# A change to a kernel

A Trainium2 kernel in raw Bass. Each change is traced through the code before it is run; then its result is given, and at the end why.

## The inputs

From the reference program:

~~~python
D_MODEL = 1024
BATCH = 1
SEQ = 512
DEPTH = 2
GLA_HEADS = 4
GLA_DK = 64
GLA_DV = 128
GLA_RANK = 16
GLA_TAU = 16.0
GLA_CHUNK = 64
DIFF_HEADS = 4
DIFF_DH = 64
DIFF_DV = 2 * DIFF_DH
Q_BLOCK = 128
A_QK = GLA_HEADS * GLA_DK
A_V = GLA_HEADS * GLA_DV
B_QK = DIFF_HEADS * 2 * DIFF_DH
B_V = DIFF_HEADS * DIFF_DV
EVEN_IN = 2 * A_QK + 2 * A_V + GLA_RANK + 2 * B_QK + B_V
EVEN_MIX = A_V + B_V
DIL_PATTERNS = ((128, 1), (512, 4), (2048, 16))
DIL_GROUPS = 3
DIL_HEADS = 4
DIL_DH = 128
ODD_IN = DIL_GROUPS * 3 * DIL_HEADS * DIL_DH
ODD_MIX = DIL_HEADS * DIL_DH
D_FF = 2816
CONV_W = 3
EPS = 1e-6
N_EVEN = (DEPTH + 1) // 2
N_ODD = DEPTH // 2
GRID_W = 64
CTX_LEN = 256
HEAD_DIM = 64
ATTN_WIDTH = D_MODEL // 2
N_Q_HEADS = ATTN_WIDTH // HEAD_DIM
N_KV_HEADS = 2
Q_GROUP = N_Q_HEADS // N_KV_HEADS
KV_WIDTH = N_KV_HEADS * HEAD_DIM
ATTN_SCALE = HEAD_DIM ** -0.5
ROPE_THETA = 10000.0
POOL_WINDOWS = (2, 4, 8, 16)
POOL_WIDTH = D_MODEL - ATTN_WIDTH
CHUNK = 128
N_MOD = 9
def setup_inputs(seed=0):
    out = dict(first_inputs(seed))
    for name, value in second_inputs(seed + 1).items():
        if name != "x":
            out[name + "_2"] = value
    return out
def setup_inputs(seed=0):
    import zlib
    import numpy as np
    out = dict(_drawn_inputs(seed))
    spreads = {}
    factors = {'norm_ffn': 2.999,
     'ev_b_a': 2.961,
     'ev_gla_gain': 6.311,
     'ev_dq_gain': 4.566,
     'ev_dk_gain': 4.969,
     'ev_lq1': 6.184,
     'ev_lk1': 8.0,
     'ev_diff_gain': 4.793,
     'od_q_gain': 8.0,
     'od_k_gain': 8.0,
     'ffn_conv_b': 6.192,
     'ctx_2': 8.0,
     'c_ctx_2': 4.253,
     'b_mod_2': 5.589,
     'norm_g_2': 3.245,
     'qk_norm_g_2': 8.0,
     'pool_scale_2': 8.0,
     'v_norm_g_2': 21.575,
     'b_sp_2': 31.081,
     'ev_lq2': 8.0,
     'ev_lk2': 8.0}
    for name, (base, spread) in spreads.items():
        noise = np.random.default_rng([zlib.crc32(name.encode()), seed]).standard_normal(out[name].shape)
        drawn = base * np.exp(spread * noise) if base else spread * noise
        out[name] = __import__('jax').numpy.asarray(drawn.astype(out[name].dtype))
    for name, factor in factors.items():
        out[name] = (out[name] * factor).astype(out[name].dtype)
    return out
~~~

## The kernel

This version passes the check below. Parts that the changes do not touch are left out, as marked.

~~~python
from contextlib import ExitStack
import numpy as np
import concourse.bass as bass
from concourse import mybir
F32 = mybir.dt.float32
F32R = mybir.dt.float32r
U32 = mybir.dt.uint32
ALU = mybir.AluOpType
ACT = mybir.ActivationFunctionType
AX_X = mybir.AxisListType.X
P = 128
D = 1024
DC = D // P
S = 512
TT = S // P
CTX = 256
FF = 2816
FC = FF // P
SLAB = 2048
WPOOL = 512
GROUPS = [(0, 8), (8, 16), (16, FC)]
EPS = 1e-6
N_MOD = 9
DIL = (1, 4, 16)
POOL_WINDOWS = (2, 4, 8, 16)
PLAN = {}
_n = 0
for _name, _k in [("even_in", 13), ("even_out", 4), ("conv0", 34), ("odd_in0", 9), ("odd_in1", 9), ("odd_out", 4),
                  ("conv1", 34), ("ctx_ffn", 34), ("ffn00", 34), ("a_in", 5), ("ctx_kv", 1),
                  ("a_out", 4), ("ffn01", 34), ("ffn10", 34), ("c_in", 8), ("c_out", 4), ("ffn11", 34)]:
    PLAN[_name] = (_n, _k)
    _n += _k
NSLAB = _n
NORM_ROUND = {"mix0": None, "cffn0": ("even", 0), "mix1": ("conv0", 2), "cffn1": ("odd", 0), "ctx0": None,
              "m00": ("conv1", 2), "ctx1": ("ctx_ffn", 2), "m01": ("ffn00", 2), "m02": ("a", 0), "m10": ("ffn01", 2),
              "m11": ("ffn10", 2), "m12": ("c", 0)}
NORM = {n: i for i, n in enumerate(NORM_ROUND)}
HALVED = {"cffn0": ("even_out", 0, "conv0"), "mix1": ("conv0", 30, "odd_in0"), "cffn1": ("odd_out", 0, "conv1"),
          "m01": ("ffn00", 30, "a_in"), "m02": ("a_out", 0, "ffn01"), "m10": ("ffn01", 30, "ffn10"),
          "m11": ("ffn10", 30, "c_in"), "m12": ("c_out", 0, "ffn11")}
EXTRA = {}
for _name, (_last, _i, _next) in HALVED.items():
    assert PLAN[_next][0] == PLAN[_last][0] + _i + 4
# ... lines 44 to 49 stand in the diff
        else [(c, 0, TOKENS[n]) for c in range(8)] for n in NORM}
UNITS = {n: [(c, a, a + HS) for a in range(0, TOKENS[n], HS) for c in range(8)] for n in NORM}
SQ_AT, SUM_AT, STAT_AT = {}, {}, {}
_a = _b = _c = 0
for _name in NORM:
    SQ_AT[_name], SUM_AT[_name], STAT_AT[_name] = _a, _b, _c
    _a, _b, _c = _a + len(SUMS[_name]), _b + len(SUMS[_name]) - 1, _c + (2 if _name in HALVED else 1)
HALVED_ROUNDS = {NORM_ROUND[n] for n in HALVED}
HALVED_AT = {NORM_ROUND[n]: HALVED[n][:2] for n in HALVED}
ROUND, ROUND_BEFORE = {}, {}
_n, _prev = 0, None
for _name, _k in [("even", 1), ("conv0", 3), ("odd", 1), ("conv1", 3), ("ctx_ffn", 3), ("ffn00", 3), ("a", 1),
                  ("ffn01", 3), ("ffn10", 3), ("c", 1), ("ffn11", 3)]:
    for _j in range(_k):
        ROUND[_name, _j], ROUND_BEFORE[_name, _j] = _n, _prev
        _n, _prev = _n + (12 if (_name, _j) in HALVED_ROUNDS else 8), (_name, _j)
def written(r, c, first_half=False):
    return ROUND[r] + c + 1 + (4 if r in HALVED_ROUNDS and c >= 4 and not first_half else 0)
SPLIT = {}
_n = 0
for _name, _k in [("mix0", 16), ("even", 8), ("cffn0", 16), ("conv0", FC), ("mix1", 16), ("odd", 4), ("cffn1", 16),
                  ("conv1", FC), ("ctx0", 8), ("ctx_ffn", FC), ("m00", 16), ("ffn00", FC), ("m01", 16),
                  ("a", 8), ("m02", 16), ("ffn01", FC), ("m10", 16), ("ffn10", FC), ("m11", 16), ("c", 8), ("m12", 16),
                  ("ffn11", FC)]:
    SPLIT[_name] = (_n, _k)
    _n += _k
PC = {}
_n = 0
for _name, _k in [("eps", 1), ("norm_mix", 16), ("norm_ffn", 16), ("conv_w", 2 * 3 * 2 * FC), ("conv_b", 2 * 2 * FC),
                  ("norm_g", 48), ("b_mod", 144), ("b_a", 2), ("gla_gain", 1), ("dq_gain", 1), ("dk_gain", 1),
                  ("diff_gain", 1), ("lam4", 4), ("odq", 1), ("odk", 1), ("qkn", 2), ("pool_scale", 4),
                  ("v_norm", 8)]:
    PC[_name] = _n
    _n += _k
NPAR = _n
KC_IDENT, KC_M1024, KC_M128, KC_M64, KC_CAUSAL, KC_ONES = 0, 128, 256, 384, 512, 640
NKEEP = 768
KE_GLA, KE_SCAN, NEVEN = 0, 128, 640
KO_NEAR, KO_G1, KO_G2, NODD = 0, 2048, 2176, 2304
KA_ROT, KA_COS, KA_SIN, KA_CNT, NA = 0, 128, 640, 1152, 1152 + 2048
NEG = -1e30
SM_MAX, SM_SUM = 8, 12
LN_EXP_SET = 6
LAMBDA_INIT = 0.2
SILU_CH = {n: FC * i for i, n in enumerate(["conv0", "conv1", "ctx_ffn", "ffn00", "ffn01", "ffn10", "ffn11"])}
CONV_CH = {"conv0": 0, "conv1": FC}
MOD = {"conv0": (0, 0, 1, 0), "conv1": (0, FC, 1, 2 * FC), "ffn00": (0, 2 * FC, 2, 4 * FC),
       "ffn01": (0, 4 * FC, 2, 6 * FC), "ffn10": (16, 6 * FC, 2, 8 * FC)}
NBLOCK = 2 * N_MOD * DC
def build(nc, stream, mod_stream, c_rows, params, xT, ctxT, keep, k_even, k_odd, k_a, w_a2, pool_w, w_spT, b_sp, out):
    def ts(i, n):
        return bass.ts(i, n)
    with ExitStack() as es:
        def sb(name, shape, dt=F32):
# ... lines 104 to 109 stand in the diff
        raw = sb("raw", [P, 2, SLAB])
        whi = sb("whi", [P, 2, SLAB], F32R)
        wlo = sb("wlo", [P, 2, SLAB], F32R)
        stg = sb("stg", [P, 2, S])
        sq = sb("sq", [P, 2, S])
        ss = sb("ss", [P, S])
        rstd = sb("rstd", [P, 2, S])
        par = sb("par", [P, NPAR])
        kp = sb("kp", [P, NKEEP])
        modT = sb("modT", [P, 144, 2])
        modA = sb("modA", [P, 8, 8])
        gates = sb("gates", [P, 7, 8])
        ident_r = sb("ident_r", [P, P], F32R)
        causal_r = sb("causal_r", [P, P], F32R)
        small = sb("small", [P, 64])
        crow = sb("crow", [P, 2, D])
        mraw = sb("mraw", [P, 2, D])
        ident = kp[:, KC_IDENT:KC_IDENT + P]
        causal = kp[:, KC_CAUSAL:KC_CAUSAL + P]
        ones = kp[:, KC_ONES:KC_ONES + P]
        mean_of = {D: kp[:, KC_M1024:KC_M1024 + P], 128: kp[:, KC_M128:KC_M128 + P], 64: kp[:, KC_M64:KC_M64 + P]}
        def scope(tensors):
            made = []
            with ExitStack() as own:
# ... lines 134 to 145 stand in the diff
            ("aq", [P, 2, S]), ("ak", [P, 2, S]), ("sag", [P, 4, S]), ("bq", [P, 4, S]), ("bk", [P, 4, S]),
            ("av", [P, TT, S]), ("bv", [P, TT, S]), ("arT", [16, S]), ("wa2", [16, 256]), ("ke", [P, NEVEN]),
            ("gt", [P, 4, S]), ("decay", [P, 2, 8]), ("attm", [P, 2, S]), ("gb", [P, 2, S]), ("kk", [P, 2, S]),
            ("kkT", [P, 2, S]), ("gst", [P, 2, 7, P])])
        _, *dtmp = scope([("below", [P, 24 * S + S + 256 + NEVEN + 4 * S + 16 + 2 * S]),
                          ("dP", [P, 2, 2 * S]), ("dW", [P, 2, S]), ("dWT", [P, 2, S])])
        oq, okk, ov, ko, ko_r, oP, oW, oWT, oo = scope([
            ("oq", [P, 6, S]), ("okk", [P, 6, S]), ("ov", [P, 3, TT, 256]), ("ko", [P, NODD]), ("ko_r", [P, NODD], F32R),
            ("oP", [P, 2, 768]), ("oW", [P, 2, 768]), ("oWT", [P, 2, 768]), ("oo", [P, 4, S])])
        qa, kall, vall, pp, pa, pb, pd, ka, wpool, rot, aP, aW, aWT = scope([
            ("qa", [P, 4, S]), ("kall", [P, CTX + S]), ("vall", [P, 6, P]), ("pp", [P, 4, 16 + S]),
            ("pa", [P, 16 + S]), ("pb", [P, 16 + S]), ("pd", [P, 4, S]), ("ka", [P, NA]), ("wpool", [P, 4, P]),
            ("rot", [P, 2, S]), ("aP", [P, 2, 768]), ("aW", [P, 2, 768]), ("aWT", [P, 2, 768])])
        _, hc_hi, hc_lo = scope([("below_hc", [P, 26 * S + 224]), ("hc_hi", [P, DC, CTX], F32R),
                                 ("hc_lo", [P, DC, CTX], F32R)])
        u, vt, wsp, bsp, sv, vss = scope([
            ("u", [P, 8, S]), ("vt", [P, TT, D]), ("wsp", [P, 8, P]), ("bsp", [P, 8, P]), ("sv", [P, 2, S]),
            ("vss", [P, 16])])
        pairs = [es.enter_context(nc.psum_tensor(f"banks{i}", [P, 2, 512], F32)) for i in range(4)]
        flat = [p_[:].rearrange("p b n -> p (b n)") for p_ in pairs]
        bank = [pairs[i // 2][:, i % 2, :] for i in range(8)]
        acc = [[bank[0], bank[1]], [bank[2], bank[3]]]
        aux = bank[4:8]
        raw_loaded = [sem("raw_loaded0"), sem("raw_loaded1")]
        whi_done = sem("whi_done")
        wlo_done = sem("wlo_done")
        wlo_pool_done = sem("wlo_pool_done")
        slab_done = sem("slab_done")
        half_done = sem("half_done")
        stg_ready = sem("stg_ready")
        hi_done = sem("hi_done")
        lo_done = sem("lo_done")
        x_written = sem("x_written")
        x_loaded = sem("x_loaded")
        par_loaded = sem("par_loaded")
        stage_loaded = sem("stage_loaded")
        sq_ready = sem("sq_ready")
        sum_done = sem("sum_done")
        hc_hi_done = sem("hc_hi_done")
        hc_lo_done = sem("hc_lo_done")
        ctx_normed = sem("ctx_normed")
        stat_done = sem("stat_done")
        rstd_ready = sem("rstd_ready")
        dve_step = sem("dve_step")
        act_step = sem("act_step")
        pool_step = sem("pool_step")
        tap_done = sem("tap_done")
        center_done = sem("center_done")
        silu_done = sem("silu_done")
        ctx_loaded = sem("ctx_loaded")
        mod_loaded = [sem("mod_loaded0"), sem("mod_loaded1")]
        mod_col = sem("mod_col")
        crow_loaded = sem("crow_loaded")
        crow_ready = sem("crow_ready")
        small_ready = sem("small_ready")
        masks_ready = sem("masks_ready")
        stored = sem("stored")
        def att_sems(n):
            return {k: sem(f"{n}_{k}") for k in ("scores", "negmax", "probs", "weights", "turned", "copied", "mixed",
                                                 "taken")}
        def hn_sems(n):
            return {k: sem(f"{n}_{k}") for k in ("sq", "stat", "rstd", "out")}
        sem_diff, sem_odd, sem_a = att_sems("diff"), att_sems("odd"), att_sems("rope")
        hn = hn_sems("hn")
        HN = {}
        n = 0
        for name, k in [("qk", 8), ("gla", 4), ("diff", 4), ("odd0", 12), ("odd1", 12), ("a", 5), ("ctx", 1)]:
            HN[name] = (n, k)
            n += k
        gla = {k: sem(f"gla_{k}") for k in ("la", "abs", "b", "eb", "kk", "turned", "copied", "kv", "state", "att",
                                            "masked", "out", "taken", "lastdiff")}
        lam_sem = {k: sem(f"lam_{k}") for k in ("prod", "sum", "exp")}
        rope = {k: sem(f"rope_{k}") for k in ("rot", "done")}
        poolm = {k: sem(f"poolm_{k}") for k in ("diff", "mixed")}
        cmix = {k: sem(f"cmix_{k}") for k in ("ss", "rs", "v", "mixed", "sv")}
        DIFF_U = [(hd, t) for hd in range(4) for t in range(TT)]
        ODD_U = [(hh, r) for hh in range(2) for r in range(4)]
        A_U = [(hd, t) for hd in range(8) for t in range(TT)]
        def slab_of(name, i=0):
            return PLAN[name][0] + i
# ... lines 226 to 231 left out
        def w_hi(s):
            return xhi[:, EXTRA[s]] if s in EXTRA else whi[:, s % 2]
        def w_lo(s):
            return xlo[:, EXTRA[s]] if s in EXTRA else wlo[:, s % 2]
        nf, nmx = PC["norm_ffn"], PC["norm_mix"]
        PLAIN = {"mix0": nmx, "cffn0": nf, "mix1": nmx + 8, "cffn1": nf + 8}
        ADAPTED = {"ctx0": (0, 0, 1), "ctx1": (1, 24, 1), "m00": (2, 0, 0), "m01": (3, 24, 0), "m02": (4, 48, 0),
# ... lines 239 to 243 left out
        def norm_shift(norm, c):
            if norm in PLAIN:
                return None
            _, k, w = ADAPTED[norm]
# ... lines 248 to 254 left out
        def _(sp):
# ... lines 256 to 272 left out
            sp.dma_start(cx[:], ctxT.rearrange("(c p) t -> p c t", p=P)).then_inc(ctx_loaded, 16)
            loads(first, NSLAB)
            for c in range(DC):
                sp.wait_ge(x_written, written(("ffn11", 2), c))
                sp.dma_start(out[c * P:(c + 1) * P, :], x[:, c, :]).then_inc(stored, 16)
            sp.wait_ge(stored, 16 * DC)
        @block.tensor
        def _(pe):
# ... lines 281 to 308 left out
            def first_pair(norm, js0=(0, 1)):
# ... lines 310 to 313 left out
                for kc in range(DC):
                    unit_ready(norm, kc)
                    for i in range(2):
                        half_out(n0 + i, kc, DC, js[i], h_hi, h_lo, 0)
                    if norm in HALVED and kc == 4:
                        stat(norm, 1)
                for i in range(2):
                    for kc in range(DC):
                        if i == 0:
                            unit_ready(norm, 8 + kc)
                        last = half_out(n0 + i, kc, DC, js[i], h_hi, h_lo, HS)
                    last.then_inc(slab_done, 1)
            def halved(norm, a_hi, a_lo, K, split0):
# ... lines 327 to 334 left out
                for i in (2, 3):
# ... lines 336 to 341 left out
                    last.then_inc(slab_done, 1)
# ... lines 343 to 345 left out
            def slab_out(s, slot, a_hi, a_lo, K, T, js=(0, 1), split0=None):
# ... lines 347 to 357 left out
                last.then_inc(slab_done, 1)
            def slab_tokens(s, slot, tiles, col0=0, ncol=256):
                slab_split(s)
                for i, tok in enumerate(tiles):
                    o = acc[slot][i // 2][:, 256 * (i % 2):256 * (i % 2) + ncol]
                    for kc in range(DC):
# ... lines 364 to 368 left out
                        last = mm(o, a_h, w_l, start=False, stop=(kc == DC - 1))
                last.then_inc(slab_done, 1)
# ... lines 371 to 384 left out
            def ffn(name, T, split_h=None, lead=0, middle=None, early=None):
                s, n0 = slab_of(name), SPLIT[name][0]
                if not lead:
                    slabs(s, 2, h_hi, h_lo, DC, T, split0=split_h)
                if middle:
                    stat(middle, 0)
                slabs(s + 2, 6, h_hi, h_lo, DC, T)
                slabs(s + 8, 8, h_hi, h_lo, DC, T)
                slabs(s + 16, 4, mid_hi[:, 0], mid_lo[:, 0], 8, T, split0=n0)
                slabs(s + 20, 6, h_hi, h_lo, DC, T)
                slabs(s + 26, 4, mid_hi[:, 1], mid_lo[:, 1], 8, T, split0=n0 + 8)
                if early:
                    stat(early, 0)
            def last_round(name, T):
                slabs(slab_of(name, 30), 4, mid_hi[:, 0], mid_lo[:, 0], 6, T, split0=SPLIT[name][0] + 16)
            def last_halved(name, norm):
                halved(norm, mid_hi[:, 0], mid_lo[:, 0], 6, SPLIT[name][0] + 16)
# ... lines 402 to 440 left out
            slabs(s + 2, 4, h_hi, h_lo, DC, S)
            for i in range(6, 9):
                slab_out(s + i, (s + i) % 2, h_hi, h_lo, DC, S)
# ... lines 444 to 520 left out
            halved("cffn0", h_hi, h_lo, DC, SPLIT["even"][0])
            ffn("conv0", S, lead=2)
            last_halved("conv0", "mix1")
            for ps in range(2):
                s = slab_of(f"odd_in{ps}")
                for i in range(6):
                    if ps or i >= 2:
                        slab_out(s + i, (s + i) % 2, h_hi, h_lo, DC, S)
# ... lines 529 to 558 left out
            ffn("ctx_ffn", CTX, split_h=SPLIT["ctx0"][0], middle="m00")
            last_round("ctx_ffn", CTX)
# ... lines 561 to 567 left out
            for kc in range(DC):
# ... lines 569 to 572 left out
            for i in range(4):
                o = acc[slot][1][:, P * i:P * i + P]
                for kc in range(DC):
# ... lines 576 to 579 left out
            last.then_inc(slab_done, 1)
            pe.wait_ge(stage_loaded, 80)
            def rotate(i):
# ... lines 583 to 585 left out
                src = qa[:, i, :] if i < 4 else kall[:, CTX:]
# ... lines 587 to 590 left out
            slab_out(s + 3, (s + 3) % 2, h_hi, h_lo, DC, S)
# ... lines 592 to 594 left out
            slab_out(s + 4, (s + 4) % 2, h_hi, h_lo, DC, S)
# ... lines 596 to 599 left out
            for kc in range(DC):
                pe.wait_ge(hc_hi_done, kc + 1)
                pe.wait_ge(hc_lo_done, kc + 1)
                three(acc[slot][0][:, 0:CTX], w_tile(whi, slot, kc, 0), w_tile(wlo, slot, kc, 0), hc_hi[:, kc, :],
                      hc_lo[:, kc, :], kc == 0, kc == 7)
            for i in range(2):
                o = acc[slot][1][:, P * i:P * i + P]
                for kc in range(DC):
# ... lines 608 to 611 left out
            last.then_inc(slab_done, 1)
            head_stats("ctx", [0], 64, CTX)
# ... lines 614 to 637 left out
            halved("m02", h_hi, h_lo, DC, SPLIT["a"][0])
# ... lines 639 to 642 left out
            s = slab_of("c_in")
            for i in range(2, 4):
                slab_out(s + i, (s + i) % 2, h_hi, h_lo, DC, S)
# ... lines 646 to 656 left out
            halved("m12", h_hi, h_lo, DC, SPLIT["c"][0])
# ... lines 658 to 660 left out
        def _(act):
# ... lines 662 to 667 left out
            def split_next(s, i2=0):
                if s + 2 < NSLAB:
                    act.wait_ge(raw_loaded[s % 2], 16 * ((s + 2) // 2 + 1) + 8 * i2)
                    act.wait_ge(slab_done, s + 1 + i2)
# ... lines 672 to 777 left out
            def ffn(name, kind, T, layer, middle=None, early=None):
                s0, n0 = slab_of(name), SPLIT[name][0]
                def chunk(s, slot, c, i2, n, dst):
# ... lines 781 to 786 left out
                    act.wait_ge(slab_done, s + 1 + i2)
                    if kind == "conv":
# ... lines 789 to 791 left out
                        A(cg[:, b, 0:T], g, ACT.Identity, scale=par[:, bass.ds(wc + 2 * 2 * FC + c + i2, 1)],
                          bias=par[:, bass.ds(bc + c + i2, 1)]).then_inc(center_done, 1)
                        A(cv[:, b, 0:T], v, ACT.Identity, scale=par[:, bass.ds(wc + 2 * 2 * FC + FC + c + i2, 1)],
                          bias=par[:, bass.ds(bc + FC + c + i2, 1)]).then_inc(center_done, 1)
                    else:
                        act.wait_ge(stg_ready, n - 1 + i2)
                        A(sg[:, b, 0:T], g, ACT.Silu).then_inc(silu_done, 1)
# ... lines 799 to 801 left out
                    if kind == "conv":
                        act.wait_ge(tap_done, 4 * (CONV_CH[name] + c) + 2 + 4 * i2)
                        A(sg[:, b, 0:T], cg[:, b, 0:T], ACT.Silu).then_inc(silu_done, 1)
# ... lines 805 to 808 left out
                def up(s, c0, cnt, slot_mid, between=None):
                    assert (n0 + c0) % 2 == 0
                    tail = 2 if name in MOD and MOD[name][1] + MOD[name][2] * (c0 + cnt - MOD[name][0]) == NBLOCK else 0
                    for j in range(2):
                        chunk(s + j, (s + j) % 2, c0 + j, 0, n0 + c0 + j, mid_hi[:, slot_mid, j, 0:T])
                    if between:
                        between()
                    with act.Fori(0, (cnt - tail) // 2 - 1) as i:
                        for j in range(2):
                            chunk(s + 2 + j, (s + j) % 2, c0 + 2 + j, 2 * i, n0 + c0 + 2 + j,
                                  mid_hi[:, slot_mid, bass.ds(2 * i + 2 + j, 1), 0:T])
                    for j in range(cnt - tail, cnt):
                        chunk(s + j, (s + j) % 2, c0 + j, 0, n0 + c0 + j, mid_hi[:, slot_mid, j, 0:T])
# ... lines 822 to 859 left out
            def take(name, i, dst, w=S):
                s = slab_of(name, i)
                act.wait_ge(slab_done, s + 1)
# ... lines 863 to 883 left out
            for i in range(2):
                s = slab_of("even_in", 3 + i)
                act.wait_ge(slab_done, s + 1)
# ... lines 887 to 911 left out
            for i in range(4):
                s = slab_of("even_in", 9 + i)
                act.wait_ge(slab_done, s + 1)
# ... lines 915 to 930 left out
            A(small[:, 2:4], aux[2][:, 0:2], ACT.Exp).then_inc(lam_sem["exp"], 1)
            attention(sem_diff, 0, 16, lambda n: (DIFF_U[n][1] + 1) * P, 2, 0.125, dtmp[0], dtmp[2])
            head_norm("diff", [bq[:, j, :] for j in range(4)], ready=lambda i: act.wait_ge(sem_diff["taken"], i + 1))
            for j in range(4):
                split_hi(SPLIT["even"][0] + 4 + j, h_hi[:, 4 + j, :])
            act.dma_start(mraw[:, 0], mod_stream[0]).then_inc(mod_loaded[0], 16)
            halved("cffn0", ACT.Silu)
            ffn("conv0", "conv", S, 0)
            halved("mix1")
            act.wait_ge(slab_done, slab_of("odd_in0"))
            act.dma_start(ko[:], k_odd).then_inc(stage_loaded, 16)
            for ps in range(2):
                nm = f"odd_in{ps}"
                if ps:
                    act.wait_ge(sem_odd["mixed"], 8)
                for i in range(6):
                    qk, j = (oq, okk)[i % 2], 2 * (i // 2)
                    take(nm, i, qk[:, j, :])
                    head_step(f"odd{ps}", 2 * i, slab_of(nm, i), [qk[:, j, :], qk[:, j + 1, :]])
                for g in range(3):
                    s = slab_of(nm, 6 + g)
                    act.wait_ge(slab_done, s + 1)
                    A(ov[:, g, 0:2, :], acc[s % 2][0][:].rearrange("p (t n) -> p t n", n=256), ACT.Copy)
                    split_next(s)
                    if g == 0:
                        head_step(f"odd{ps}", 12, s, [])
                projections_taken(act, nm)
                attention(sem_odd, 8 * ps, 8 * ps + 8, lambda n: 768, 1, 128.0 ** -0.5, oP, oWT)
            for j in range(4):
                split_hi(SPLIT["odd"][0] + j, h_hi[:, j, :])
            halved("cffn1", ACT.Silu)
            def ctx_in():
                for k in range(8):
                    square("ctx0", k)
                load_ln_exp()
                inverse("ctx0")
                for u in range(8):
                    unit_hi("ctx0", u)
            ffn("conv1", "conv", S, 1, early=ctx_in)
            last_round(slab_of("conv1", 30), "m00")
            def m00_inverse():
                load_ln_exp()
                inverse("m00")
            def m00_units():
                for u in range(16):
                    unit_hi("m00", u)
            def ctx1_inverse():
                load_ln_exp()
                inverse("ctx1")
            ffn("ctx_ffn", "swiglu", CTX, 0, middle=m00_inverse, early=m00_units)
            last_round(slab_of("ctx_ffn", 30), "ctx1")
            ffn("ffn00", "swiglu", S, 0, middle=ctx1_inverse)
            halved("m01")
            act.wait_ge(slab_done, slab_of("a_in"))
            act.dma_start(ka[:], k_a).then_inc(stage_loaded, 16)
            for i in range(2):
                take("a_in", i, qa[:, 2 * i, :])
                head_step("a", 2 * i, slab_of("a_in", i), [qa[:, 2 * i, :], qa[:, 2 * i + 1, :]])
            act.dma_start(wpool[:], pool_w.rearrange("g p n -> p g n")).then_inc(stage_loaded, 16)
            act.wait_ge(ctx_normed, 8)
            for c in range(4):
                A(hc_hi[:, c, :], cx[:, c, :], ACT.Copy).then_inc(hc_hi_done, 1)
            take("a_in", 2, kall[:, CTX:])
            head_step("a", 4, slab_of("a_in", 2), [kall[:, CTX:]])
            for c in range(4, 8):
                A(hc_hi[:, c, :], cx[:, c, :], ACT.Copy).then_inc(hc_hi_done, 1)
            take("a_in", 3, pp[:, 0, 8:8 + S])
            head_inverse(HN["a"][0] + 4)
            take("a_in", 4, pp[:, 2, 8:8 + S])
            act.wait_ge(slab_done, slab_of("ctx_kv") + 1)
            head_square(HN["ctx"][0], acc[slab_of("ctx_kv") % 2][0][:, 0:CTX], CTX)
            take("ctx_kv", 0, kall[:, 0:CTX], w=CTX)
            head_inverse(HN["ctx"][0], CTX)
            hn_count[0] += 1
            projections_taken(act, "ctx_kv")
            attention(sem_a, 0, 32, lambda n: 768, 1, 0.125, aP, aWT)
            for j in range(8):
                split_hi(SPLIT["a"][0] + j, h_hi[:, j, :])
            halved("m02", ACT.Silu)
            ffn("ffn01", "swiglu", S, 0)
# ... lines 1011 to 1017 stand in the diff
                s = slab_of("c_in", i)
                act.wait_ge(slab_done, s + 1)
                for j in range(2):
                    A(u[:, 2 * i + j, :], acc[s % 2][j][:], ACT.Gelu_apprx_tanh)
                split_next(s)
            for i in range(4):
                s = slab_of("c_in", 4 + i)
                act.wait_ge(slab_done, s + 1)
                for j in range(2):
                    A(vt[:, 2 * j:2 * j + 2, 256 * i:256 * i + 256],
                      acc[s % 2][j][:].rearrange("p (t n) -> p t n", n=256), ACT.Gelu_apprx_tanh)
                split_next(s)
            load_ln_exp()
            act.wait_ge(whi_done, slab_of("c_out") + 2)
            for t in range(TT):
                A(sv[:].rearrange("p b n -> p (b n)"), vt[:, t, :], ACT.Square, accum_out=vss[:, t:t + 1])\
                    .then_inc(cmix["ss"], 1)
                act.wait_ge(cmix["ss"], t + 1)
            link(A(vss[:, 4:8], vss[:, 0:4], ACT.Ln, scale=1.0 / D, bias=par[:, PC["eps"]:PC["eps"] + 1]))
            A(vss[:, 8:12], vss[:, 4:8], ACT.Exp, scale=-0.5).then_inc(cmix["rs"], 1)
            act.wait_ge(cmix["rs"], 1)
            for t in range(2):
                A(vt[:, t, :], vt[:, t, :], ACT.Copy, scale=vss[:, 8 + t:9 + t]).then_inc(cmix["v"], 1)
            for j in range(8):
                split_hi(SPLIT["c"][0] + j, h_hi[:, j, :])
            halved("m12", ACT.Silu)
            ffn("ffn11", "swiglu", S, 0)
            last_round(slab_of("ffn11", 30))
        @block.vector
        def _(dve):
            V = nc.vector
            step = [0]
            def link(ins):
                step[0] += 1
                ins.then_inc(dve_step, 1)
                dve.wait_ge(dve_step, step[0])
            WD = SLAB - WPOOL
            def split_next(s, i2=0):
                if s + 2 < NSLAB:
                    dve.wait_ge(whi_done, s + 3 + i2)
                    dve.wait_ge(slab_done, s + 1 + i2)
                    V.tensor_tensor(wlo[:, s % 2, 0:WD], raw[:, s % 2, 0:WD], whi[:, s % 2, 0:WD].bitcast(F32),
                                    ALU.subtract).then_inc(wlo_done, 1)
            def stg_free(n):
                if n >= 2:
                    dve.wait_ge(hi_done, n - 1)
                    dve.wait_ge(lo_done, n - 1)
            def split_extra(s):
                dve.wait_ge(whi_done, s + 1)
                V.tensor_tensor(w_lo(s)[:, 0:WD], raw[:, s % 2, 0:WD], w_hi(s)[:, 0:WD].bitcast(F32),
                                ALU.subtract).then_inc(wlo_done, 1)
            def add_square(norm, k):
                c, a, b = SUMS[norm][k]
                dve.wait_ge(sq_ready, SQ_AT[norm] + k + 1)
                if k >= 2:
                    dve.wait_ge(sum_done, SUM_AT[norm] + k - 1)
                V.tensor_tensor(ss[:, a:b], ss[:, a:b], sq[:, k % 2, a:b], ALU.add).then_inc(sum_done, 1)
            def unit_y(norm, u):
                c, a, b = UNITS[norm][u]
                n = SPLIT[norm][0]
                dve.wait_ge(rstd_ready, STAT_AT[norm] + (u // 8 if norm in HALVED else 0) + 1)
                x_ready(dve, norm, c)
                free = n - 1 if u < 2 else n if u < 4 else n + u - 3
                if free > 0:
                    dve.wait_ge(hi_done, free)
                    dve.wait_ge(lo_done, free)
                V.scalar_tensor_tensor(out=stgh[:, u % 4, :], in0=res[TOKENS[norm]][:, c, a:b], scalar=norm_scale(norm, c),
                                       in1=rstd[:, RSTD_SLOT[norm], a:b], op0=ALU.mult, op1=ALU.mult)\
                    .then_inc(stg_ready, 1)
            def unit_lo(norm, u):
                c, a, b = UNITS[norm][u]
                dve.wait_ge(hi_done, SPLIT[norm][0] + u + 1)
                y, hi, shift = stgh[:, u % 4, :], h_hi[:, c, a:b].bitcast(F32), norm_shift(norm, c)
                if shift is None:
                    V.tensor_tensor(h_lo[:, c, a:b], y, hi, ALU.subtract).then_inc(lo_done, 1)
                else:
                    V.scalar_tensor_tensor(out=h_lo[:, c, a:b], in0=y, scalar=shift, in1=hi, op0=ALU.add,
                                           op1=ALU.subtract).then_inc(lo_done, 1)
            def units(norm):
                cnt = len(UNITS[norm])
# ... lines 1098 to 1102 left out
            def residual_half(s, r, gate, first_half, order):
                if first_half:
                    dve.wait_ge(half_done, order)
                else:
                    dve.wait_ge(slab_done, s + 1)
# ... lines 1108 to 1155 left out
            def residual(s, r, T, gate):
                i = s[1]
                dve.wait_ge(slab_done, s[0] + i + 1)
# ... lines 1159 to 1199 left out
            def ffn(name, kind, T, layer, gate, middle=None, early=None):
                s0, n0 = slab_of(name), SPLIT[name][0]
                def chunk(s, slot, c, i2, n):
                    b = n % 2
                    g, v = acc[slot][0], acc[slot][1]
                    if kind == "conv":
                        wc = PC["conv_w"] + layer * 3 * 2 * FC
                        k0 = CONV_CH[name] + c
                        for h, (buf, ps) in enumerate(((cg, g), (cv, v))):
# ... lines 1209 to 1218 left out
                        right = cv[:, b, 0:T]
# ... lines 1220 to 1224 left out
                    V.tensor_tensor(stg[:, b, 0:T], sg[:, b, 0:T], right, ALU.mult).then_inc(stg_ready, 1)
# ... lines 1226 to 1309 left out
            def take(name, i, dst, w=S):
                s = slab_of(name, i)
                dve.wait_ge(slab_done, s + 1)
# ... lines 1313 to 1364 left out
            for i in range(4):
                s = slab_of("even_in", 9 + i)
                dve.wait_ge(slab_done, s + 1)
# ... lines 1368 to 1435 left out
            for ps in range(2):
# ... lines 1437 to 1447 left out
                for g in range(3):
                    s = slab_of(nm, 6 + g)
                    dve.wait_ge(slab_done, s + 1)
# ... lines 1451 to 1478 left out
            def ctx1_norm():
                dve.wait_ge(rstd_ready, STAT_AT["ctx1"] + 1)
                for c in range(8):
                    link(V.scalar_tensor_tensor(out=cx[:, c, :], in0=cx[:, c, :], scalar=norm_scale("ctx1", c),
                                                in1=rstd[:, RSTD_SLOT["ctx1"], 0:CTX], op0=ALU.mult, op1=ALU.mult))
                    V.tensor_scalar(cx[:, c, :], cx[:, c, :], norm_shift("ctx1", c), None, ALU.add)\
                        .then_inc(ctx_normed, 1)
            ffn("ctx_ffn", "swiglu", CTX, 0, 0, early=lambda: units("m00"))
            last_round("ctx_ffn", CTX, 0, "ctx1")
# ... lines 1488 to 1491 left out
            def a_out(i):
                t_ = qa[:, i, :] if i < 4 else kall[:, CTX:]
                g = qn if i < 4 else qn + 1
                head_out("a", i, t_, par[:, g:g + 1], t_)
            def rotary(i):
                t_ = qa[:, i, :] if i < 4 else kall[:, CTX:]
# ... lines 1498 to 1510 left out
            for c in range(8):
                dve.wait_ge(hc_hi_done, c + 1)
                V.tensor_tensor(hc_lo[:, c, :], cx[:, c, :], hc_hi[:, c, :].bitcast(F32), ALU.subtract)\
# ... lines 1514 to 1527 left out
            take("ctx_kv", 0, vall[:, 0:2, :].rearrange("p t n -> p (t n)"), w=CTX)
            head_out("ctx", 0, kall[:, 0:CTX], par[:, qn + 1:qn + 2], kall[:, 0:CTX], CTX)
# ... lines 1530 to 1554 left out
            for i in range(8):
                s = slab_of("c_in", i)
# ... lines 1557 to 1578 left out
        def _(pool):
            G = nc.gpsimd
            WD = SLAB - WPOOL
# ... lines 1582 to 1586 left out
            def split_w(slot, whi_at, done_at):
                pool.wait_ge(whi_done, whi_at)
                if done_at is not None:
                    pool.wait_ge(slab_done, done_at)
# ... lines 1591 to 1620 left out
            def ffn(name, T):
                s0, n0 = slab_of(name), SPLIT[name][0]
                def up(s, c0, cnt, slot_mid):
                    with pool.Fori(0, cnt // 2) as i:
                        for j in range(2):
                            split_w((s + j) % 2, s + j + 3 + 2 * i, s + j + 1 + 2 * i)
                            pool.wait_ge(hi_done, n0 + c0 + j + 1 + 2 * i)
                            G.tensor_tensor(mid_lo[:, slot_mid, bass.ds(2 * i + j, 1), 0:T],
                                            stg[:, (n0 + c0 + j) % 2, 0:T].unsqueeze(1),
                                            mid_hi[:, slot_mid, bass.ds(2 * i + j, 1), 0:T].bitcast(F32),
# ... lines 1631 to 1648 left out
            ffn("ctx_ffn", CTX)
# ... lines 1650 to 1670 left out
            splits(slab_of("c_in"), 8)
# ... lines 1672 to 1679 left out
def slab(w, cols):
# ... lines 1681 to 1683 left out
    return out.reshape(8, P, 256).transpose(1, 0, 2).reshape(P, SLAB)
# ... lines 1685 to 1718 left out
    s += ffn_slabs(w13[1, 0], w2[1, 0])
    s += wide(g["w_in_c_2"][0], 0, 8) + wide(g["w_out_c_2"][0], 0, 4)
    s += ffn_slabs(w13[1, 1], w2[1, 1])
    assert len(s) == NSLAB
    return np.stack(s)
def modulation_stream(w_mod):
    w = np.asarray(w_mod).reshape(2, D, N_MOD * DC, P).transpose(0, 2, 3, 1)
    return np.ascontiguousarray(w).reshape(NBLOCK, P, D)
def parameter_table(i):
    g = {k: np.asarray(v) for k, v in i.items()}
    def both(a):
        return np.concatenate([a.reshape(-1), a.reshape(-1)])
    parts = {
        "eps": np.full(P, EPS, np.float32), "norm_mix": g["norm_mix"], "norm_ffn": g["norm_ffn"],
        "conv_w": g["ffn_conv_w"], "conv_b": g["ffn_conv_b"], "norm_g": g["norm_g_2"], "b_mod": g["b_mod_2"],
        "b_a": g["ev_b_a"], "gla_gain": g["ev_gla_gain"], "dq_gain": both(g["ev_dq_gain"]),
        "dk_gain": both(g["ev_dk_gain"]), "diff_gain": g["ev_diff_gain"],
        "odq": g["od_q_gain"], "odk": g["od_k_gain"],
        "qkn": np.concatenate([both(g["qk_norm_g_2"][0, 0]), both(g["qk_norm_g_2"][0, 1])]),
        "pool_scale": g["pool_scale_2"], "v_norm": g["v_norm_g_2"],
    }
    table = np.zeros((P, NPAR), np.float32)
    for name, a in parts.items():
        c = columns(a)
        table[:, PC[name]:PC[name] + c.shape[1]] = c
    for j, name in enumerate(["ev_lq1", "ev_lq2", "ev_lk1", "ev_lk2"]):
        table[:64, PC["lam4"] + j] = g[name].reshape(-1)
    return table
def constants():
    p = np.arange(P)
    keep = np.zeros((P, NKEEP), np.float32)
    keep[:, KC_IDENT:KC_IDENT + P] = np.eye(P)
    keep[:, KC_M1024:KC_M1024 + P] = 1.0 / D
    keep[:, KC_M128:KC_M128 + P] = 1.0 / 128
    keep[:, KC_M64:KC_M64 + P] = (p[:, None] // 64 == p[None] // 64) / 64.0
    keep[:, KC_CAUSAL:KC_CAUSAL + P] = np.where(p[None] <= p[:, None], 0.0, NEG)
    keep[:, KC_ONES:KC_ONES + P] = 1.0
    t = np.arange(S)
    even = np.zeros((P, NEVEN), np.float32)
    even[:, KE_GLA:KE_GLA + P] = (p[:, None] <= p[None]) & (p[:, None] // 64 == p[None] // 64)
    even[:, KE_SCAN:KE_SCAN + S] = t[None] % 64 != 0
    odd = np.zeros((P, NODD), np.float32)
    for r in range(4):
        dist = (r + 4 * p)[:, None] - t[None]
        odd[:, KO_NEAR + r * S:KO_NEAR + (r + 1) * S] = np.where((dist >= 0) & (dist <= 128), 0.0, NEG)
    n = p[:, None] - p[None]
    odd[:, KO_G1:KO_G1 + P] = np.where(n >= 0, 0.0, NEG)
    odd[:, KO_G2:KO_G2 + P] = np.where((n >= 0) & (n % 4 == 0), 0.0, NEG)
    a = np.zeros((P, NA), np.float32)
    inv = np.float32(10000.0) ** (-np.arange(0, 32, 2, dtype=np.float32) / np.float32(32))
    rows, cols = (t // 64).astype(np.float32), (t % 64).astype(np.float32)
    for f in range(P):
        d = f % 64
        angle = (rows if d < 32 else cols) * inv[d % 16]
        a[f, KA_COS:KA_COS + S] = np.cos(angle)
        a[f, KA_SIN:KA_SIN + S] = np.sin(angle)
        if d % 32 < 16:
            a[f + 16, KA_ROT + f] = -1.0
        else:
            a[f - 16, KA_ROT + f] = 1.0
    for g, w in enumerate(POOL_WINDOWS):
        count = np.clip(t + w // 2, 0, S) - np.clip(t - w // 2, 0, S)
        a[:, KA_CNT + g * S:KA_CNT + (g + 1) * S] = 1.0 / count
    return keep, even, odd, a
def kernel(**inputs):
    import concourse.bacc as bacc
    from concourse.bass_utils import run_bass_kernel_spmd
    g = {k: np.asarray(v) for k, v in inputs.items()}
    keep, even, odd, rotary = constants()
    arrays = {
        "stream": weight_stream(g),
        "mod_stream": modulation_stream(g["w_mod_2"]),
        "c_rows": np.ascontiguousarray(np.broadcast_to(
            np.concatenate([g["c_2"].reshape(-1), g["c_ctx_2"].reshape(-1)])[None], (P, 2 * D))),
        "params": parameter_table(g),
        "xT": np.ascontiguousarray(g["x"][0].T),
        "ctxT": np.ascontiguousarray(g["ctx_2"][0].T),
        "keep": keep, "k_even": even, "k_odd": odd, "k_a": rotary,
        "w_a2": np.ascontiguousarray(g["ev_w_a2"][0]),
        "pool_w": np.ascontiguousarray(g["pool_w_2"][0]),
# ... lines 1799 to 1805 stand in the diff
    build(nc, out=out, **aps)
    r = run_bass_kernel_spmd(nc, [arrays], core_ids=[0])
    return np.ascontiguousarray(r.results[0]["out"].T)[None]
~~~

## The check

Each version is built for the chip and then run in the instruction-level simulator with its race detector on. The run must end, and the outputs must be finite and agree with the reference within bounds. A version can fail by a data race, a semaphore race, a deadlock, NaN or inf, wrong values, a read of memory that it has not written, or a refusal by the build. The simulator fills memory that was never written with NaN and refuses most reads of bytes that still belong to an earlier tile.

## Change 1, to the kernel above

~~~diff
--- before.py
+++ after.py
@@ -44,6 +44,7 @@
     for _j in range(2):
         EXTRA[PLAN[_next][0] + _j] = _j
 HS = S // 2
+PAD_MID = 456
 RSTD_SLOT = {n: 1 if n == "m00" else 0 for n in NORM}
 TOKENS = {n: CTX if n in ("ctx0", "ctx1") else S for n in NORM}
 SUMS = {n: [(c, 0, S) for c in range(4)] + [(c, a, a + HS) for a in (0, HS) for c in range(4, 8)] if n in HALVED
@@ -104,6 +105,7 @@
             return es.enter_context(nc.sbuf_tensor(name, shape, dt))
         def sem(name):
             return es.enter_context(nc.semaphore(name))
+        sb("below_x", [P, 224])
         x = sb("x", [P, DC, S])
         h_hi = sb("h_hi", [P, DC, S], F32R)
         h_lo = sb("h_lo", [P, DC, S], F32R)
@@ -134,12 +136,12 @@
                 for name, shape, *dt in tensors:
                     made.append(own.enter_context(nc.sbuf_tensor(name, shape, dt[0] if dt else F32)))
             return made
-        mid_hi, mid_lo, sg, cg, cv = scope([
-            ("mid_hi", [P, 2, 8, S], F32R), ("mid_lo", [P, 2, 8, S], F32R), ("sg", [P, 2, S]),
+        _, mid_hi, mid_lo, sg, cg, cv = scope([
+            ("below_mid", [P, PAD_MID]), ("mid_hi", [P, 2, 8, S], F32R), ("mid_lo", [P, 2, 8, S], F32R), ("sg", [P, 2, S]),
             ("cg", [P, 2, S]), ("cv", [P, 2, S])])
-        _, cx = scope([("below_cx", [P, 38 * S]), ("cx", [P, DC, CTX])])
+        _, cx = scope([("below_cx", [P, PAD_MID + 38 * S]), ("cx", [P, DC, CTX])])
         res = {S: x, CTX: cx}
-        _, xhi, _, xlo = scope([("below_xhi", [P, 8 * S]), ("xhi", [P, 2, SLAB], F32R), ("below_xlo", [P, 8 * S]),
+        _, xhi, _, xlo = scope([("below_xhi", [P, PAD_MID + 8 * S]), ("xhi", [P, 2, SLAB], F32R), ("below_xlo", [P, 8 * S]),
                                 ("xlo", [P, 2, SLAB], F32R)])
         stgh = stg[:].rearrange("p b (h n) -> p (b h) n", n=HS)
         (aq, ak, sag, bq, bk, av, bv, arT, wa2, ke, gt, decay, attm, gb, kk, kkT, gst) = scope([
@@ -1011,7 +1013,7 @@
             halved("m10", ACT.Silu)
             ffn("ffn10", "swiglu", S, 0)
             halved("m11", ACT.Gelu_apprx_tanh)
-            act.wait_ge(slab_done, slab_of("c_in"))
+            act.wait_ge(slab_done, slab_of("c_in") + 2)
             act.dma_start(wsp[:], w_spT.rearrange("g q p -> q g p")).then_inc(stage_loaded, 16)
             act.dma_start(bsp[:], b_sp).then_inc(stage_loaded, 16)
             for i in range(4):
@@ -1799,7 +1801,7 @@
         "w_spT": np.ascontiguousarray(g["w_sp_2"][0].transpose(0, 2, 1)),
         "b_sp": np.ascontiguousarray(np.broadcast_to(g["b_sp_2"][0][None], (P, 8, P))),
     }
-    nc = bacc.Bacc("TRN2", target_bir_lowering=False, num_devices=1, dynamic_dma_scratch_size=2048)
+    nc = bacc.Bacc("TRN2", target_bir_lowering=False, num_devices=1, dynamic_dma_scratch_size=1024)
     aps = {n: nc.dram_tensor(n, a.shape, mybir.dt.from_np(a.dtype), kind="ExternalInput").ap()
            for n, a in arrays.items()}
     out = nc.dram_tensor("out", (D, S), F32, kind="ExternalOutput").ap()
~~~

### Trace

1. The diff, hunk by hunk.
- `PAD_MID = 456`: a new constant, 456 fp32 elements, 1824 bytes a partition.
- `sb("below_x", [P, 224])`: 896 bytes before `x`; taken alone, this hunk moves every persistent tensor and the common base B of the scopes up.
- First scope, `below_cx`, `below_xhi`: `mid_hi`, `mid_lo`, `sg`, `cg`, `cv`, `cx`, `xhi`, `xlo` move up 456 elements against B. The even, `dtmp`, odd, a, `hc` and c scopes keep their offsets.
- ScalarE's wait before the `wsp` and `bsp` loads goes from `slab_done >= slab_of("c_in")` to `+ 2`.
- `dynamic_dma_scratch_size` goes from 2048 to 1024.

2. Layout. `scope` closes its stack before it returns, so all scopes start at B and alias. Offsets in elements from B, without allocator padding:
- `mid_hi` 456..8648 (slot 1 from 4552), `mid_lo` 8648..16840 (slot 1 from 12744), `sg` 16840..17864, `cg` ..18888, `cv` ..19912.
- `cx` 456+19456 = 19912..21960, directly above `cv` as before.
- `xhi` 4552..8648, exactly `mid_hi` slot 1; `xlo` 12744..16840, exactly `mid_lo` slot 1.
- The moved tensors keep their relation to each other. Only relations with unmoved scopes change.

3. Space, in bytes a partition. Persistent: `x`, `h_hi`, `h_lo`, `raw`, `whi`, `wlo` 98304; `stg`, `sq`, `ss`, `rstd` 14336; `par` (NPAR 601) 2404; `kp` 3072; `modT`, `modA`, `gates` 1632; `ident_r`, `causal_r` 1024; `small` 256; `crow`, `mraw` 16384. Sum 137412, with `below_x` 138308.
- Even scope: 2048+6144+4096+512+256+640+2048+16+4096+1792 = 21648 elements.
- Odd scope: 6144+3072+4608+4608+2048 = 20480. `cx` scope: 21504 before, 21960 now, 87840 bytes, the new maximum.
- Total 138308+87840+1024 = 227172 against 229376, 2204 spare. Before: 137412+86592+2048 = 226052, so growth is 1120. Rounding of about 25 tensors to 32 bytes costs under 800. The sum fits.
- 456·4 and 224·4 are multiples of 32, so alignment is kept.

4. The scratch. The Trainium skill, "DMA: Bandwidth & Descriptors", places the descriptor rings of GpSimd-issued DMAs in this SBUF carveout, and says DMAs from SP and ACT do not use it. All printed `dma_start` calls are on `sp` or `act`. Parts of the GpSimd block are left out, and on a minimum size the Trainium skill does not say.

5. c scope against `xhi`/`xlo`. `u` 0..4096, `vt` 4096..8192, `wsp` 8192..9216, `bsp` 9216..10240, `sv` 10240..11264.
- Before, `xhi` ended at 8192 and missed `wsp`. Now it covers `wsp` elements 0..456.
- `EXTRA` gives `xhi` to slabs `c_in` and `c_in`+1, which TensorE reads in `first_pair`, with `last.then_inc(slab_done, 1)` for i = 0, 1. With s0 = `slab_of("c_in")`, those bring the count to s0+1 and s0+2. The new wait is s0+2, which closes the overwrite.

6. Can s0+2 be reached while ScalarE waits? `first_pair` needs the 16 units of "m11" and the split extras. ScalarE produces its share in `halved("m11", ...)`, which precedes the wait in program order; its body is left out. The two slabs use slots s%2 apart, so neither waits for the Gelu reads that follow. TensorE's loop `range(2, 4)` starts after. No cycle shows in the printed lines. The loads land later, but their readers go by `stage_loaded`, whose count is unchanged.

7. After c: extras for `ffn11` are written during "m12". `xhi` now also covers `wsp` 0..456. `wsp` is read by TensorE's mixing, whose results feed `SPLIT["c"]` units that `c_out` slabs consume. `vt`, under `xhi` as well, is read by the same mixing stage, so a `slab_done` wait on `c_out` covers both. ScalarE's writer of `xhi` is left out.

8. a scope. `qa` 0..2048, `kall` ..2816, `vall` ..3584, `pp` 3584..5696, `pa` ..6224, `pb` ..6752, `pd` ..8800, `ka` 8800..12000, `wpool` 12000..12512, `rot` 12512..13536, `aP` ..15072, `aW` ..16608, `aWT` 16608..18144.
- `ka` is loaded after `slab_done >= slab_of("a_in")`, when all `ffn00` slabs are done but extras are live. `xhi` ends at 8648, below 8800; `xlo` starts at 12744, above 12000. Clear.
- `wpool` overlapped `xlo` from 12288 before and no longer does.
- `xlo` now reaches 16840, 232 elements into `aWT`. `aWT` is written after `projections_taken(act, "ctx_kv")`; the next extras come in "m02", after `a_out` inputs that derive from the attention. `aW`, wholly under `xlo`, is read earlier than `aWT`, so the ordering depends on the extras' wait, tied to `a_out` progress.

9. `hc`. `below_hc` is 13312+224 = 13536, so `hc_hi` 13536..15584 and `hc_lo` ..17632. ScalarE writes `hc_hi` after `take("a_in", 1, ...)`, whose `slab_done >= s+1` means both extra slabs are done. `cx` at 19912 lies above `hc_lo` and `aWT`, so it survives until `hc_lo` reads it.

10. odd scope. `oq` 0..3072, `okk` ..6144, `ov` ..9216, `ko` 9216..11520, `ko_r` 11520..13824, `oP` ..15360, `oW` ..16896, `oWT` ..18432, `oo` 18432..20480.
- `ko` is loaded after `slab_done >= slab_of("odd_in0")`: 9216 is above 8648 and 11520 below 12744. Clear.
- `ko_r` overlaps a smaller part of `xlo` than before.
- `xhi` now reaches further into `ov`, written after slabs 6 to 8. `xlo` reaches 16840, still inside `oW`.
- `cx` moves from 19456 to 19912 and still overlaps the top of `oo`, a subset of the old overlap. Its load waits are left out.

11. even scope. `xhi` 4552..8648 now covers the first 456 of `bk` (8192..10240), besides `bq`. `bk` is read by the score matmuls, which TensorE issues before `halved("cffn0")`; the Trainium skill, "PSUM — Partial Sum Buffer", states that matmuls complete in program order. Any `slab_done` value for `even_out` therefore covers them. `xlo` 12744..16840 stays inside `bv`, `arT`, `wa2`, `ke`, `gt` (15744..17792) and `dtmp`'s `dP` start: `below` = 12288+512+256+640+2048+16+1024 = 16784. So `xlo` now reaches 56 elements into `dP`, which it missed before. `dP` is attention scratch, consumed before `head_norm("diff")` and the `even_out` inputs, so the same chain orders it.
- `cx` now touches `gst` 19856..21648 and above; the old range already overlapped `gst`.

12. FFN tensors against earlier scopes. `mid_hi`, `mid_lo`, `sg`, `cg`, `cv` are first written after `slab_done >= s+1` of the FFN's first slab, later than all `*_out` slabs. `cv` now covers more of `oo`, which feeds `SPLIT["odd"]` before `odd_out`. All are written under their own names before reads, since no instruction moved. `below_x` and `below_mid` are never accessed.

13. Weighing. Space fits by about 2 KiB. The riskiest new access is the `wsp` load over the top 456 elements of `xhi`, closed by `act.wait_ge(slab_done, slab_of("c_in") + 2)`. The other new overlaps (`bk`, `dP`, `aWT`) sit behind slab-count chains, partly in lines left out. The printed lines show no fault, so the version should pass; a race on an extras write or a refusal over space remains the smaller possibility.

Verdict before the run: it passes the check (chance of passing: 80 in 100).

### Result

The version passed the check. It also gave the right result on a Trainium2 chip.

## Why change 1 passed

A near version failed with a data race:

~~~text
RaceCondition: Single-core race (core 0)
WRITE(wsp) without proper synchronization with prior op READ(xhi) which is PE instruction #14606, but this WRITE is only synchronized with PE instructions through #14586. The current op is SDMA packets on HWDGE queue of Activation (qActDynamicHW) engines 0,1,2,3,4,5,6,7,8,9,10,11,12,13,14,15 (#152 on engine 0).
Prior Instruction I-12331 :  PE Matmult out=[dt.float32@banks0_set:[[1024, 128], [1, 256]]] in=[dt.float32r@h_lo_set+3072:[[4096, 128], [1, 256]], dt.float32r@xhi_set+3584:[[4096, 128], [1, 128]]] start_tensor_calc=False stop_tensor_calc=False tile_size=(128, 128) tile_position=(0, 0) 
[cut]
~~~

From that version to this one:

~~~diff
--- before.py
+++ after.py
@@ -1014,5 +1014,5 @@
             ffn("ffn10", "swiglu", S, 0)
             halved("m11", ACT.Gelu_apprx_tanh)
-            act.wait_ge(slab_done, slab_of("c_in"))
+            act.wait_ge(slab_done, slab_of("c_in") + 2)
             act.dma_start(wsp[:], w_spT.rearrange("g q p -> q g p")).then_inc(stage_loaded, 16)
             act.dma_start(bsp[:], b_sp).then_inc(stage_loaded, 16)
~~~

The scopes alias from one base, and `PAD_MID` moves `xhi` while the c scope stays. `xhi` now spans elements 4552..8648 from the base and `wsp` 8192..9216, so they share 456 elements; before, `xhi` ended at 8192 and the layout alone kept them apart.

The shared bytes are `xhi` elements 3640..4096, in slot 1, which `EXTRA` gives to slab `c_in`+1. The read in the message, `xhi_set+3584` with 128 columns, covers 3584..3712 and reaches into them.

The rule comes from the message and the code: the `wsp` load must be ordered after TensorE's last read of those bytes, and here the wait on `slab_done` does that. With s0 = `slab_of("c_in")`, the count s0 covers the slabs before `c_in`; `first_pair` then adds one increment for each of its two slabs. The near version waited for s0 and was synchronized through #14586 only, while I-12331 is #14606. `act.wait_ge(slab_done, slab_of("c_in") + 2)` waits for the last matmul of both slabs, and the Trainium skill, "PSUM — Partial Sum Buffer", states that matmuls complete in program order. Without that wait the DMA could overwrite weights still being read; no run of the near version on a chip is shown.

The trace in hindsight. The forecast was right. Step 5 decided it: `xhi` over `wsp` 0..456, closed by the count s0+2.

Step 3 is false in "NPAR 601": the printed terms sum to 603, so `par` is 2412 bytes, the persistent sum 137420, the total 227180 with 2196 spare, and the earlier total 226060. The growth of 1120 and the even scope's 21648 stand.

Step 11 is false in its offsets, which are 2048 too high for `bk` and `gt`. `bk` spans 6144..8192 and lay under `xhi` already; the tensor that `xhi` newly covers by 456 elements is `av`, 8192..10240, so the argument about the score matmuls concerns the wrong tensor, and step 13 repeats the name `bk`. `bv` spans 10240..12288 and lies below `xlo`, and `gt` spans 13696..15744. `xlo` covers the top of `arT`, then `wa2`, `ke`, `gt`, `decay` and `attm`, and it newly reaches 56 elements into `gb` as well as `dP`, both of which start at 16784.

Step 12 is false in "`cv` now covers more of `oo`": `cv` lay wholly inside `oo` (18432..20480) before, at 18432..19456, and does so now, at 18888..19912. It is `cg` that newly reaches into `oo`.

Steps 4, 6, 7, 8, 10 and 11 rested partly on left-out lines. The pass settles the space sum, the halved scratch, the possible wait cycle and the overlaps with `av`, `gb`, `dP` and `aWT`.

To carry over. When padding shifts some aliased SBUF scopes and leaves others in place, recompute each range from the common base, and for every new overlap check that the writer's waits, its own or earlier ones, cover the last accesses to the old tensor, matmul reads and those of the other engines alike.
